# A change to a kernel

A Trainium2 kernel in raw Bass for eight cores. Each change is traced through the code before it is run; then its result is given, and at the end why.

## The inputs

From the reference program:

~~~python
D_MODEL = 1024
BATCH = 4
SEQ = 4096
DEPTH = 1
N_MEM = 256
CONV_WIDTH = D_MODEL
CONV_K = 3
POOL_WINDOWS = (2, 4, 8, 16)
POOL_GROUPS = len(POOL_WINDOWS)
POOL_WIDTH = D_MODEL
POOL_GROUP_DIM = POOL_WIDTH // POOL_GROUPS
X_HEADS = 4
X_HEAD_DIM = D_MODEL // X_HEADS
X_WIDTH = X_HEADS * X_HEAD_DIM
N_BRANCH = 3
D_FF = ((8 * D_MODEL // 3 + 255) // 256) * 256
EPS = 1e-6
IN_SPLITS = (CONV_WIDTH, CONV_WIDTH, CONV_WIDTH, POOL_WIDTH, X_WIDTH, D_MODEL, D_MODEL, D_MODEL)
D_IN = sum(IN_SPLITS)
kernel_name = "hybrid_gated_conv_pool_memxattn_block"
def setup_inputs(seed: int = 0) -> dict:
    key = jax.random.key(seed)
    ks = jax.random.split(key, 20)
    f32 = jnp.float32
    L = DEPTH
    def nrm(k, shape, fan_in):
        return jax.random.normal(k, shape, f32) * (fan_in ** -0.5)
    def gain(k, shape):
        return 1.0 + 0.05 * jax.random.normal(k, shape, f32)
    return {
        "x": jax.random.normal(ks[0], (BATCH, SEQ, D_MODEL), f32),
        "mem": jax.random.normal(ks[1], (BATCH, N_MEM, D_MODEL), f32),
        "norm_mix": gain(ks[2], (L, D_MODEL)),
        "w_in": nrm(ks[3], (L, D_MODEL, D_IN), D_MODEL),
        "conv_w": nrm(ks[4], (L, CONV_K, CONV_WIDTH), CONV_K),
        "w_conv_out": nrm(ks[5], (L, CONV_WIDTH, D_MODEL), CONV_WIDTH),
        "w_pool": nrm(ks[6], (L, POOL_GROUPS, POOL_GROUP_DIM, POOL_GROUP_DIM), POOL_GROUP_DIM),
        "pool_scale": gain(ks[7], (L, POOL_WIDTH)),
        "norm_mem": gain(ks[8], (L, D_MODEL)),
        "w_kv": nrm(ks[9], (L, D_MODEL, 2 * X_WIDTH), D_MODEL),
        "w_xattn_out": nrm(ks[10], (L, X_WIDTH, D_MODEL), X_WIDTH),
        "w_out": nrm(ks[11], (L, D_MODEL, D_MODEL), D_MODEL),
        "norm_ffn": gain(ks[12], (L, D_MODEL)),
        "w_gate": nrm(ks[13], (L, D_MODEL, D_FF), D_MODEL),
        "w_up": nrm(ks[14], (L, D_MODEL, D_FF), D_MODEL),
        "w_down": nrm(ks[15], (L, D_FF, D_MODEL), D_FF),
        "norm_final": gain(ks[16], (D_MODEL,)),
    }
~~~

## The kernel

This version passes the check below. Parts that the changes do not touch are left out, as marked.

~~~python
import numpy as np
import concourse.bass as bass
import concourse.mybir as mybir
from concourse.bass_utils import run_bass_kernel_spmd
F32 = mybir.dt.float32
BF16 = mybir.dt.bfloat16
AF = mybir.ActivationFunctionType
ALU = mybir.AluOpType
AX = mybir.AxisListType
P = 128
D = 1024
KC = 8
# ... lines 13 to 19 stand in the diff
DIN = 8192
DFF = 2816
NF = DFF // P
NMEM = 256
SW = 2048
RING = 12
# ... lines 26 to 34 stand in the diff
    def __init__(self, nc, known):
        self.nc, self.known = nc, known
        self.handles, self.count, self.over = {}, {}, {}
    def handle(self, sem):
        if sem not in self.handles:
            self.handles[sem] = self.nc.alloc_semaphore(sem)
        return self.handles[sem]
    def done(self, sem, *steps, by=1):
        self.count[sem] = self.count.get(sem, 0) + by
        for s in steps:
            assert s not in self.over, s
            self.over[s] = (sem, self.count[sem])
        return self.handle(sem), by
    def dma(self, sem, *steps):
        return self.done(sem, *steps, by=16)
    def at(self, *step):
        sem, value = self.known["over"][step] if self.known else ("counting", 1)
        return self.handle(sem), value
class Engine:
    def __init__(self, engine):
        self.engine, self.passed = engine, {}
    def wait_ge(self, sem, value):
        if self.passed.get(sem.name, 0) < value:
            self.passed[sem.name] = value
            self.engine.wait_ge(sem, value)
class Banks:
    def __init__(self):
        self.next, self.base, self.old, self.holder = 0, {}, {}, {}
    def turn(self, n):
        b = self.next
        while b + n > 8:
            b = 0
        self.next = (b + n) % 8
        return b
    def take(self, product, n):
        return self.put(product, self.turn(n), n)
    def put(self, product, b, n):
        self.base[product] = b
        self.old[product] = {self.holder[b + i] for i in range(n) if b + i in self.holder}
        self.holder.update((b + i, product) for i in range(n))
        return b
def ring_places():
    place, before, holder = {}, {}, {}
    turn, kept = 0, set()
# ... lines 79 to 87 left out
    def conv(hf, g):
        new(*[("in", hf, o, g) for o in (C_A, U_A, B_A)])
# ... lines 90 to 114 left out
    kept.update(place[("td", n)] for n in range(4))
    new(*[("gu", 0, c) for c in range(9, NF)])
    new(*[("as", n) for n in AS])
    new(*[("gu", 1, c) for c in range(NF)])
# ... lines 119 to 125 stand in the diff
W_DOWN = ((0, 2, 22), (11, 2, 40), (3, 2, 24), (14, 2, 42), (7, 2, 32), (18, 2, 36), (9, 2, 34), (20, 2, 38),
          (5, 2, 26), (16, 2, 28), (2, 1, 30), (13, 1, 31))
W_DOWN_AT = {k + i: a + i for k, n, a in W_DOWN for i in range(n)}
W_DOWN_C = (3, 4, 5, 6, 7, 9, 8, 10, 11, 12, 13, 13)
W_DOWN_FREED = (None, None, None, None, 0, 2, 1, 3, 4, 6, 7, 7)
D_GROUPS = ((0, 2), (3, 2), (7, 2), (9, 2), (5, 2), (2, 1))
# ... lines 132 to 138 stand in the diff
STAT.update({("mem", mt): 9 + mt for mt in range(2)})
STAT.update({("b", i): 11 + i for i in range(NT)})
# ... lines 141 to 144 left out
HB_TURN = {user: n for n, user in enumerate(HB_USERS)}
TMP_OF = {("y", 0, i): t for i, t in enumerate((5, 1, 6, 4, 0, 5, 1, 6))}
TMP_OF.update({("y", 1, i): t for i, t in enumerate((5, 4, 0, 1, 6, 5, 4, 0))})
PLACE, BEFORE = ring_places()
BANKS_C = ((2, 0, 4), (4, 2, 0), (0, 4, 2), (2, 0, 4), (0, 2, 4), (2, 4, 0), (4, 0, 2), (0, 2, 4))
BANKS_M = tuple(((2, 4, 0), (4, 0, 2), (0, 2, 4))[j % 3] for j in range(8))
ROLES = ((0, 1, 5, 4, 6), (0, 4, 5, 1, 6))
def emit(nc, known):
    steps = Steps(nc, known)
    done, dma, at = steps.done, steps.dma, steps.at
    banks = Banks()
    def din(name, shape):
        return nc.dram_tensor(name, list(shape), F32, kind="ExternalInput")
    x_d = din("x", (HALO + 2 * TM, D))
    mem_d = din("mem", (NMEM, D))
    gains_d = din("gains", (4, P, D))
# ... lines 161 to 181 left out
    HA = sb("hA", (P, KC, HC), BF16)
    AR = sb("arena", (P, 44 * 1024), BF16)
    T = [sb("tmp%d" % i, (P, TH), F32) for i in range(7)]
    gBs = [sb("gB%d" % i, (P, D), F32) for i in range(2)]
# ... lines 186 to 191 left out
    sm = sb("smx", (P, 48), F32)
# ... lines 193 to 196 left out
    def atoms(a0, n):
        return AR[:, a0 * 1024:(a0 + n) * 1024]
    def eight(a0):
        return atoms(a0, 8).rearrange("p (k t) -> p k t", k=8)
    zT, PT, mT, HB = eight(0), eight(8), eight(16), eight(24)
# ... lines 202 to 216 left out
    def bank(b, n=1):
        return PS[:, b * 512:(b + n) * 512]
    def of(product, n=2):
        return bank(banks.base[product], n)
    def quarter(product, q):
        return PS[:, banks.base[product] * 512 + q * 256:banks.base[product] * 512 + (q + 1) * 256]
# ... lines 223 to 229 stand in the diff
        return rg(slot, kc * 256 + c0, kc * 256 + c0 + P)
    def h_view(hf, kc, a, n):
        return HA[:, kc, TOK0 + a:TOK0 + a + n] if hf == 0 else HB[:, kc, a:a + n]
    def c_tile(i):
        return HA[:, :, TOK0 + i * P:TOK0 + (i + 1) * P]
    def hbt(user):
        return hb[HB_TURN[user] % 4]
    def hb_sem(user):
        return "hb%d_transposed" % (HB_TURN[user] % 4)
    def hb_last(user):
        return HB_USERS[HB_TURN[user] - 4]
    def st(norm, which, n=1, rows=P):
# ... lines 242 to 248 left out
        return small[:, 32 + g * 16: 32 + (g + 1) * 16]
    def ca_of(j):
# ... lines 251 to 258 stand in the diff
        return thirds(product) if hf == 0 else of(product)
    def pool_tiles(w):
        out, src, k = [], 4, 1
        while k < w:
            dst = 5 if src in (4, 6) else 6
            out.append((src, dst, k))
            src, k = dst, 2 * k
# ... lines 266 to 292 left out
    def act_sum(hf, p, n):
        if n == "S2":
# ... lines 295 to 297 left out
        k = (p % 2 * 3 + ("S1", "S3", "S4").index(n)) * KD * P
        return HA[:, :, :].rearrange("p k t -> p (k t)")[:, k:k + KD * P].rearrange("p (k t) -> p k t", k=KD)
# ... lines 300 to 305 stand in the diff
        k = ("T1", "T2", "T3", "T4").index(n)
        if q == "C":
            tile = T[5][:, 0:TM].bitcast(BF16) if 1 <= j < 5 else atoms(38, 2)
        else:
            tile = atoms(32 if q == "X" else 34, 2)
# ... lines 311 to 329 left out
    L, R = slice(0, 512), slice(512, 1024)
    def tensor(engine):
        pe = Engine(engine)
        def room(product, n, b=None):
            b = banks.take(product, n) if b is None else banks.put(product, b, n)
            for old in sorted(banks.old[product], key=str):
                pe.wait_ge(*at("emptied", old))
            return b
        def matmuls(mms):
            ins = None
            for (o, l, r, s0, s1) in mms:
                ins = engine.matmul(o, l, r, start=s0, stop=s1)
# ... lines 342 to 345 left out
        def transposed(product, user, rows, b=None):
            b = room(product, 1, b)
            pt = bank(b).bitcast(BF16).rearrange("p (k t) -> p k t", k=8)
            src = hbt(user)
            ins = None
            for kc in range(KC):
                ins = engine.transpose(pt[:, kc, 0:rows], src[:rows, kc * P:(kc + 1) * P], ident[:rows, :rows])
            return ins
        def tile(i, b=None):
            pe.wait_ge(*at("a normed", i))
            pe.wait_ge(*at("ident"))
            transposed(("tp", i), ("tp", i), HALO if i == 0 else P, b).then_inc(*done("start_ps", ("tp", i)))
        def first_c(j, k):
            off, n = FIRST[k]
            o = PS[:, (3 * j + k) * 512:(3 * j + k) * 512 + n]
            room(("C", 0, j, k), 1, 3 * j + k)
            pe.wait_ge(*at("loaded", ("in", 0, C_A, 0)))
            for i in ((0, 1, 2, 3), (4, 5, 6), (7, 8))[k]:
                pe.wait_ge(*at("h", 0, i))
            matmuls([(o, lw(("in", 0, C_A, 0), kc, j * P), h_view(0, kc, off - HALO, n), kc == 0, kc == KC - 1)
# ... lines 366 to 372 stand in the diff
                                 view(kc, i * step - off, step), kc == 0, kc == KC - 1) for kc in kcs for i in range(n)])
            if between is None:
# ... lines 375 to 378 left out
        def project(kind, hf, j, slot, sem, history=False, between=None, at_bank=None):
            pe.wait_ge(*at("loaded", slot))
            for i in range(NT):
                pe.wait_ge(*at("h", hf, i + 1 if hf == 0 else i))
            over_tokens((kind, hf, j), slot, j % 2, lambda kc, a, n: h_view(hf, kc, a, n), history, between, at_bank).then_inc(
                *done(sem, (kind, hf, j), *([("used", slot)] if j % 2 else [])))
        def mem_tiles(mt):
            pe.wait_ge(*at("mem normed", mt))
# ... lines 387 to 393 stand in the diff
                    pe.wait_ge(*at("loaded", ("kv", 4 * v + 2 * hlf + g)))
                matmuls([(PS[:, b * 512 + q * 256:b * 512 + (q + 1) * 256],
                          lw(("kv", 4 * v + 2 * hlf + q // 2), kc, (q % 2) * P), memT[:, kc, :], kc == 0, kc == KC - 1)
                         for q in range(4) for kc in range(KC)]).then_inc(
                    *done("fold_ps", ("kv", v, hlf), *[("used", ("kv", 4 * v + 2 * hlf + g)) for g in range(2)]))
        def a_fold():
            for n in range(8):
                h, hlf = n // 2, n % 2
                b = room(("afold", n), 2)
                pe.wait_ge(*at("kT", 1))
                pe.wait_ge(*at("loaded", ("qT", h)))
                matmuls([(PS[:, b * 512 + q * 256:b * 512 + (q + 1) * 256],
# ... lines 406 to 414 stand in the diff
            else:
                pe.wait_ge(*at("vT", 1))
            mms = []
            for q in range(4):
                kc = hlf * 4 + q
                o = PS[:, b * 512 + q * 256:b * 512 + (q + 1) * 256]
                for c2 in range(2):
                    if which == 0:
                        l, r = rg(slot, c2 * D + kc * P, c2 * D + (kc + 1) * P), wpool[:, g, c2, :]
                    else:
                        h, mc = kc // 2, kc % 2
                        l = vT[:, 2 * h + c2, mc * P:(mc + 1) * P]
                        r = rg(slot, (2 * h + c2) * 256, (2 * h + c2 + 1) * 256)
                    mms.append((o, l, r, c2 == 0, c2 == 1))
            matmuls(mms).then_inc(*done("fold_ps", ("fold", g, which, hlf), *([("used", slot)] if hlf else [])))
        def score(hf, i):
            b = room(("score", hf, i), 2, BANKS_C[4 + i // 2][(1, 0)[i % 2]] if hf else None)
            if hf == 0:
                pe.wait_ge(*at("A", 6))
                pe.wait_ge(*at("A", 7))
            else:
                pe.wait_ge(*at("A back"))
                pe.wait_ge(*at("h", 1, i))
# ... lines 438 to 443 stand in the diff
                project("PC", hf, j, ("PC", hf, g), "merge_ps", hf == 0)
            project("Ga", hf, j, ("in", hf, G_A, g), "merge_ps")
# ... lines 446 to 460 left out
        def pair_product(q, name, j, bk, w, x, first, *used):
            ins = None
            for k in range(4):
                ins = engine.matmul(bank(bk), w(k), x(k), start=first and k == 0, stop=k == 3, skip_group_check=True)
# ... lines 465 to 476 left out
        def pair_begin(q, j):
            even = pair_slots(q, j // 2)[0]
# ... lines 479 to 489 left out
        def pair_middle(q, j):
            even, odd = pair_slots(q, j // 2)
# ... lines 492 to 507 left out
        def merge_pairs(j):
# ... lines 509 to 516 left out
            over_tokens(("co", 1, j), ("co", 1, g), j % 2, lambda kc, a, n: zT[:, kc, a:a + n], False,
                        at_bank=BANKS_M[j][2]).then_inc(
# ... lines 519 to 523 left out
            over_tokens(("VO", 1, j), ("VO", 1, g), j % 2, lambda kc, a, n: V_PT[1][:, kc, a:a + n], False,
                        at_bank=BANKS_M[j][0]).then_inc(
# ... lines 526 to 535 left out
        def product(name, hf, c, bk, w, x, first, *used):
            ins = None
            for k in range(4):
                ins = engine.matmul(bank(bk), w(k), x(k), start=first and k == 0, stop=k == 3, skip_group_check=True)
# ... lines 540 to 574 left out
        def down_product(hf, p, name, bk, x, w, first, *used):
            ins = None
            for m in range(KD):
                if (name, p, m) == ("P1", 0, 5):
                    last_product(hf, NF - 1)
                ins = engine.matmul(bank(bk), x[:, m, :], w(m), start=first and m == 0, stop=m == KD - 1,
                                    skip_group_check=True)
# ... lines 582 to 639 left out
        for nb in range(2):
# ... lines 641 to 664 left out
        banks.next = 7
        for jj in range(2):
            project("U", 0, jj, ("in", 0, U_A, 0), "conv_ps", True)
            project("B", 0, jj, ("in", 0, B_A, 0), "conv_ps")
            if jj == 0:
# ... lines 670 to 699 stand in the diff
                for which in range(2):
                    for hlf in range(2):
                        fold(j // 2 + 1, which, hlf)
        for j in range(8):
# ... lines 704 to 713 left out
            project("B", 1, j, ("in", 1, B_A, j // 2), "conv_ps", between=(lambda: pair_end("C", 3)) if j == 3 else None,
                    at_bank=BANKS_C[j][0 if j < 3 else 2])
# ... lines 716 to 721 left out
        for hf in range(2):
# ... lines 723 to 733 left out
    def scalar(engine):
        act = Engine(engine)
        def fn(out, in_, func, **kw):
            return engine.activation(out=out, in_=in_, func=func, **kw)
# ... lines 738 to 742 left out
        def a_squares(i):
            src, rows = a_source(i)
# ... lines 745 to 808 left out
        def keep_kv(v):
            dst, name = ((kT, "kT"), (vT, "vT"))[v]
            for hlf in range(2):
                act.wait_ge(*at("kv", v, hlf))
                fn(dst[:, hlf * 4:(hlf + 1) * 4, :].rearrange("p k t -> p (k t)"), of(("kv", v, hlf)), AF.Copy).then_inc(
                    *done("take_act", (name, hlf), ("emptied", ("kv", v, hlf))))
        def softmax(hf, i):
            ex, c = T[5 + i % 2], (i % 4) * 12
            act.wait_ge(*at("maximum", hf, i))
            if i >= 2:
                act.wait_ge(*at("probabilities", hf, i - 2))
            elif hf == 1:
                act.wait_ge(*(at("CU", 1, 3) if i else at("CP4", 4)))
            else:
                act.wait_ge(*at("a normed", 0))
            for h in range(4):
# ... lines 825 to 830 stand in the diff
            if BEFORE[slot]:
                act.wait_ge(*at("used", BEFORE[slot]))
                if BEFORE[slot][0] in ("PC", "VO"):
                    act.wait_ge(*at("stored", BEFORE[slot]))
            fn(rg(slot, 0, 1024), of(("fold", g, which, 0)), AF.Copy).then_inc(
# ... lines 836 to 850 stand in the diff
                    fn(mT[:, 0:4, (n // 2) * 256:(n // 2 + 1) * 256], of(("afold", n)).rearrange("p (k m) -> p k m", k=4),
                       AF.Copy, scale=1.0 / 16.0).then_inc(*done("take_act", ("A", n), ("emptied", ("afold", n))))
            if j == 4:
                keep_kv(1)
        def gate(kind, hf, j, tile):
            act.wait_ge(*at(kind, hf, j))
            fn(T[tile][:, 0:TM], of((kind, hf, j)), AF.Sigmoid).then_inc(
                *done("gate_act", (kind + " gate", hf, j), ("emptied", (kind, hf, j))))
        def b_squares(i):
            act.wait_ge(*at("b", i))
            act.wait_ge(*at(*hb_last(("h", 1, i))))
            fn(hbt(("h", 1, i))[:, :], xb(i), AF.Square, accum_out=st(("b", i), 0)).then_inc(
# ... lines 863 to 866 left out
        def gate_a(hf, j):
            if j >= 1:
                act.wait_ge(*at("A merged", hf, j - 1))
            else:
                act.wait_ge(*at("CU", hf, 6))
            gate("Ga", hf, j, 0)
# ... lines 873 to 879 stand in the diff
        def merge_chunk(j):
            if j == 7:
# ... lines 882 to 1013 left out
        def gate_up(hf, c):
            kept = T[roles(hf, c)[0]]
# ... lines 1016 to 1087 left out
        for hf in range(2):
# ... lines 1089 to 1093 left out
    def vector(engine):
        dve = Engine(engine)
        def tt(out, in0, in1, op):
            return engine.tensor_tensor(out=out, in0=in0, in1=in1, op=op)
        def scaled(dst, src, norm, gi, rows=P):
            return engine.scalar_tensor_tensor(out=dst, in0=src, scalar=st(norm, 2, 1, rows), in1=gBs[gi][:rows, :],
                                               op0=ALU.mult, op1=ALU.mult)
        def a_norm(i):
            src, rows = a_source(i)
# ... lines 1103 to 1110 left out
        def a_take(i):
            dve.wait_ge(*at("tp", i))
            pt = bank(banks.base[("tp", i)]).bitcast(BF16).rearrange("p (k t) -> p k t", k=8)
            dst, src = (HA[:, :, TOK0 - HALO:TOK0], pt[:, :, 0:HALO]) if i == 0 else (c_tile(i - 1), pt)
# ... lines 1115 to 1117 left out
        for nb in range(2):
            dve.wait_ge(*at("gain", nb))
            engine.tensor_copy(out=gBs[0][:, nb * 512:(nb + 1) * 512], in_=bank(banks.base[("gain", nb)])).then_inc(
                *done("take_dve", ("first gain", nb), ("emptied", ("gain", nb))))
# ... lines 1122 to 1161 left out
                tt(T[1][:, HALO:TH], pair_odd_tile("C", j), ca_of(j)[:, HALO:TH], ALU.mult).then_inc(
                    *done("conv_dve", ("CU", 1, j)))
# ... lines 1164 to 1195 left out
        def maximum(hf, i):
            c = (i % 4) * 12
            dve.wait_ge(*at("score", hf, i))
            if i >= 4:
                dve.wait_ge(*at("exp", hf, i - 4))
            engine.tensor_reduce(out=sm[:, c:c + 4], in_=of(("score", hf, i)).rearrange("p (h m) -> p h m", h=4),
                                 axis=AX.X, op=ALU.max, negate=True).then_inc(*done("soft_dve", ("maximum", hf, i)))
        def probabilities(hf, i):
            c, ex, user = (i % 4) * 12, T[5 + i % 2], ("pt", hf, i)
            dve.wait_ge(*at("exp", hf, i))
            engine.reciprocal(out=sm[:, c + 8:c + 12], in_=sm[:, c + 4:c + 8]).then_inc(*done("soft_dve", ("1/sum", hf, i)))
            dve.wait_ge(*at("1/sum", hf, i))
            dve.wait_ge(*at(*hb_last(user)))
# ... lines 1209 to 1214 stand in the diff
            if BEFORE[slot]:
                dve.wait_ge(*at("used", BEFORE[slot]))
                if BEFORE[slot][0] in ("PC", "VO"):
                    dve.wait_ge(*at("stored", BEFORE[slot]))
            dve.wait_ge(*at("folded 0", g, which))
# ... lines 1220 to 1238 stand in the diff
                    engine.tensor_scalar(out=mT[:, 4:8, (n // 2) * 256:(n // 2 + 1) * 256],
# ... lines 1240 to 1245 stand in the diff
            out = {m: h_sums[m].rearrange("p (k t) -> p k t", k=4)[:, :, c] for m in h_sums}
            for i in (2 * part, 2 * part + 1, 2 * part + 4, 2 * part + 5):
                dve.wait_ge(*at("h", 1, i))
            for which in range(2):
                dve.wait_ge(*at("fold", 3, which, 1))
            tt(out["S1"], x21, x22, ALU.add).then_inc(*done("sum_dve", ("h S1", part)))
            tt(out["S3"], x11, x21, ALU.subtract).then_inc(*done("sum_dve", ("h S3", part)))
            dve.wait_ge(*at("h S1", part))
            tt(out["S2"], out["S1"], x11, ALU.subtract).then_inc(*done("sum_dve", ("h S2", part)))
            dve.wait_ge(*at("h S2", part))
            tt(out["S4"], x12, out["S2"], ALU.subtract).then_inc(*done("sum_dve", ("h sums", part)))
        def pair_sums(q, j):
            even, odd = pair_slots(q, j // 2)
# ... lines 1259 to 1281 left out
        def pair_odd(q, j, k):
            out, kept = pair_odd_tile(q, j), pair_kept(q)
# ... lines 1284 to 1363 left out
        def pooled(hf, j):
# ... lines 1365 to 1372 left out
            ins = engine.scalar_tensor_tensor(out=po[:, 0:TM], in0=T[last][:, HALO:TH], scalar=1.0 / w, in1=up[:, HALO:TH],
                                              op0=ALU.mult, op1=ALU.subtract)
            if hf == 0:
# ... lines 1376 to 1380 left out
                ins = tt(po[:, 0:16], tmp16[:, :], up[:, HALO:HALO + 16], ALU.subtract)
            ins.then_inc(*done("merge_dve", ("pooled", hf, j)))
            return po
        def x_sums(hf, p):
# ... lines 1385 to 1390 left out
            tt(x_sum("S1", p), x21, x22, ALU.add)
            tt(x_sum("S3", p), x11, x21, ALU.subtract).then_inc(*done("sum_dve", ("x sums taken", hf, p)))
            dve.wait_ge(*at("x sums taken", hf, p))
# ... lines 1394 to 1400 stand in the diff
            dve.wait_ge(*at("o", hf, i))
            dve.wait_ge(*at("o x", hf, i))
            x1 = x1_home(i) if hf else xb(i)
            tt(x1, of(("o", hf, i)), x1, ALU.add).then_inc(*done("res_dve", ("x1", hf, i), ("emptied", ("o", hf, i))))
        def norm2(user, name, src):
            dve.wait_ge(*at("root", *name))
            engine.reciprocal(out=st(name, 2), in_=st(name, 1)).then_inc(*done("norm_dve", ("rstd",) + name))
            dve.wait_ge(*at("rstd", *name))
            dve.wait_ge(*at("third gain"))
            scaled(hbt(user)[:, :], src, name, 0).then_inc(*done("norm_dve", ("normed",) + name))
# ... lines 1411 to 1510 left out
        def up_1(hf, c):
            kept, up = roles(hf, c)[:2]
# ... lines 1513 to 1518 left out
        def up_2(hf, c):
            kept, up = roles(hf, c)[:2]
# ... lines 1521 to 1676 left out
        for hf in range(2):
# ... lines 1678 to 1686 left out
    def gpsimd(engine):
        pool = Engine(engine)
        def load(slot, src):
            old = BEFORE[slot]
# ... lines 1691 to 1702 left out
        engine.dma_start(out=ident[:, :], in_=ident_d.ap()).then_inc(*dma("ident_loaded", ("ident",)))
# ... lines 1704 to 1716 left out
        engine.dma_start(out=atoms(42, 2), in_=w_pool_d.ap()).then_inc(*dma("wpool_loaded", ("wpool",)))
# ... lines 1718 to 1758 left out
    def sync(engine):
        sp = Engine(engine)
# ... lines 1761 to 1764 left out
        engine.dma_start(out=grow, in_=gains_d[0, 0:1, :]).then_inc(*dma("grow_loaded", ("grow",)))
        engine.dma_start(out=T[6][0:HALO, 0:D], in_=x_d[0:HALO, :]).then_inc(*dma("x0_loaded", ("x", 0)))
        for i in range(NT):
            engine.dma_start(out=xs(i), in_=x_rows(i)).then_inc(*dma("x%d_loaded" % (i + 1), ("x", i + 1)))
        engine.dma_start(out=small[:, :], in_=small_d.ap()).then_inc(*dma("small_loaded", ("small",)))
        engine.dma_start(out=gBs[1][:, :], in_=gains_d[1]).then_inc(*dma("gain1_loaded", ("second gain",)))
        for mt in range(2):
            engine.dma_start(out=xb(2 + mt), in_=mem_d[mt * P:(mt + 1) * P, :]).then_inc(
                *dma("xb%d_loaded" % (2 + mt), ("mem", mt)))
        sp.wait_ge(*at("A", 6))
        sp.wait_ge(*at("A", 7))
# ... lines 1776 to 1783 stand in the diff
        def store_fold(g, which):
            slot, scr = (("PC", "VO")[which], 0, g), (pc_scr, vo_scr)[which]
            sp.wait_ge(*at("loaded", slot))
            engine.dma_start(out=scr[g], in_=rg(slot, 0, SW)).then_inc(
                *dma("%s%d_stored" % (slot[0], g), ("stored", slot)))
        def load_b(i):
            if i in (2, 3):
                sp.wait_ge(*at("mem normed", i - 2))
            if i >= 4:
                sp.wait_ge(*at("b normed", i - 4))
            engine.dma_start(out=xb(i), in_=x_rows(NT + i)).then_inc(*dma("xb%d_loaded" % (i % 4), ("b", i)))
        def load_o(hf, i):
# ... lines 1796 to 1801 left out
            else:
                sp.wait_ge(*at("x1 stored", 0, i - 4 if hf == 0 else i + 4))
                sp.wait_ge(*at("normed", "o", i - 4 if hf == 0 else i + 4))
                if hf == 1 and i != 2:
                    sp.wait_ge(*{0: at("XP4", 7), 1: at("AP4", 7), 3: at("A odd 2", 7)}[i])
            engine.dma_start(out=x1_home(i) if hf else xb(i), in_=x_rows(hf * NT + i)).then_inc(
                *dma(x1_sem(hf, i) + "_loaded", ("o x", hf, i)))
        def store_x1(hf, i):
            sp.wait_ge(*at("x1", hf, i))
            engine.dma_start(out=x1_scr[hf, i], in_=x1_home(i) if hf else xb(i)).then_inc(
                *dma(x1_sem(hf, i) + "_stored", ("x1 stored", hf, i)))
        def keep_c(i):
# ... lines 1814 to 1830 stand in the diff
                for i in (first, first + 1):
                    sp.wait_ge(*at("b normed", i))
                    if i >= 1:
                        sp.wait_ge(*at("h", 1, i - 1))
                    transpose(("h", 1, i), HB[:, :, i * P:(i + 1) * P])
                if first < 4:
                    sp.wait_ge(*at("h", 1, first + 1))
                    for i in (first + 4, first + 5):
                        load_b(i)
# ... lines 1840 to 1845 stand in the diff
                store_fold(j // 2 + 1, 0)
                store_fold(j // 2 + 1, 1)
        sp.wait_ge(*at("VO", 0, 7))
        sp.wait_ge(*at("A stored"))
        engine.dma_start(out=atoms(8, 8), in_=a_scr.ap()).then_inc(*dma("a_loaded", ("A back",)))
        for i in range(NT + 2):
            if i >= 2:
                sp.wait_ge(*at("normed", "o", i - 2))
# ... lines 1854 to 1915 left out
        for hf in range(2):
# ... lines 1917 to 1933 left out
def _host_inputs(inputs):
    f = lambda a: np.ascontiguousarray(np.asarray(a, dtype=np.float32))
    x = f(inputs["x"])
    mem = f(inputs["mem"])
    B, S, _ = x.shape
# ... lines 1939 to 1987 left out
    in_maps, (B, S) = _host_inputs(inputs)
# ... lines 1989 to 1997 left out
~~~

## The check

Each version is built for the chip and then run in the instruction-level simulator with its race detector on. The run must end, and the outputs must be finite and agree with the reference within bounds. A version can fail by a data race, a semaphore race, a deadlock, NaN or inf, wrong values, a read of memory that it has not written, or a refusal by the build. The simulator fills memory that was never written with NaN and refuses most reads of bytes that still belong to an earlier tile.

## Change 1, to the kernel above

~~~diff
--- before.py
+++ after.py
@@ -13,7 +13,7 @@
 TM = 1024
 HALO = 20
 TH = TM + HALO
-B3 = TH // 3
+CU_BEFORE = 2
 TOK0 = 32
 HC = TOK0 + TM
 NT = TM // P
@@ -26,9 +26,12 @@
 EPS = 1e-6
 N_CORES = 8
 B_A, C_A, U_A, G_A, G_P, G_X = 0, 1, 2, 5, 6, 7
-FIRST = ((0, HALO + 3 * P), (HALO + 3 * P, 3 * P), (HALO + 6 * P, 2 * P))
+FIRST = ((HALO - CU_BEFORE, CU_BEFORE + 3 * P), (HALO + 3 * P, 3 * P), (HALO + 6 * P, 2 * P))
 LASTB = ((512, 512), (0, 512))
 CO = (0, 4, 1, 5, 2, 6, 3, 7)
+def before_first(kind, j):
+    reach = (2 << j // 2) - 1 if kind == "PC" else CU_BEFORE
+    return -(-(TM + reach) // 3) * 3 - TM
 XS = ("S1", "S2", "S3")
 AS = ("S1", "S4", "S3")
 class Steps:
@@ -119,7 +122,7 @@
     return place, before
 def hb_users():
     users = [("tp", i) for i in range(NT + 1)] + [("tpm", mt) for mt in range(2)]
-    users += [("pt", 0, i) for i in range(NT)] + [("h", 1, i) for i in range(NT)]
+    users += [("pt", 0, i) for i in CO] + [("h", 1, i) for i in range(NT)]
     users += [("c", 0, i) for i in range(NT)] + [("pt", 1, i) for i in range(NT)]
     return users + [("x1 kept", i) for i in range(NT)]
 KD = NF // 2
@@ -132,7 +135,7 @@
 D_STEPS = [(g, n) for g in range(6) for n in ("T3", "T2", "T4", "T1")]
 D_AT = {**{c: 1 for c in range(6, 12)}, **{c: 2 for c in range(12, NF - 1)}}
 X1_SQUARES = {4: (0, 1), 5: (2, 3), 6: (4, 5), 7: (6, 7)}
-X1_ROOT = {5: 0, 7: 1}
+X1_ROOT = {5: 0, 8: 1}
 X1_SCALED = {5: (0, 1), **{c: (c - 4,) for c in range(6, 12)}}
 NST = 56
 STAT = {("a", i): i for i in range(NT + 1)}
@@ -223,7 +226,8 @@
     def part(product, n):
         return PS[:, banks.base[product] * 512:banks.base[product] * 512 + n]
     def thirds(product):
-        return of(product, 3).rearrange("p (n c) -> p n c", n=3)[:, :, 0:B3]
+        step = (TM + before_first(product[0], product[2])) // 3
+        return of(product, 3).rearrange("p (n c) -> p n c", n=3)[:, :, 0:step]
     def rg(slot, a, b):
         return ring[:, PLACE[slot], a:b]
     def lw(slot, kc, c0):
@@ -251,8 +255,8 @@
         return T[0 if j % 2 == 0 else 3]
     def a_source(i):
         return (T[6][0:HALO, 0:D], HALO) if i == 0 else (xs(i - 1), P)
-    def lo_of(hf):
-        return 0 if hf == 0 else HALO
+    def lo_of(hf, kind="C", j=0):
+        return HALO - before_first(kind, j) if hf == 0 else HALO
     def like(ap, hf):
         return ap.rearrange("p (n c) -> p n c", n=3) if hf == 0 else ap
     def projected(product, hf):
@@ -300,6 +304,13 @@
     scrap = gBs[0]
     h_sums = {"S1": atoms(40, 2), "S2": atoms(42, 2), "S3": wx[1], "S4": wx[0]}
     pair_sets = {"C": ((1, C_A), (1, U_A)), "X": ((1, G_X), None), "A": ((1, G_A), (1, G_P))}
+    KO = gBs[1][:, :]
+    a_sums = {"T2": atoms(32, 2), "T3": atoms(34, 2), "T4": atoms(36, 2), "T1": atoms(38, 2)}
+    first_sums = {"S1": atoms(24, 2), "S2": atoms(26, 2), "S3": atoms(28, 2), "S4": atoms(30, 2)}
+    def a_block(kh, nb):
+        return mT[:, kh * 4:(kh + 1) * 4, nb * 512:(nb + 1) * 512]
+    def first_block(tk, kh):
+        return HA[:, kh * 4:(kh + 1) * 4, TOK0 + tk * 512:TOK0 + (tk + 1) * 512]
     def pair_slots(q, g):
         return tuple(("PC", 1, g) if p is None else ("in",) + p + (g,) for p in pair_sets[q])
     def pair_sum(q, j, n):
@@ -366,7 +377,8 @@
                      for kc in range(KC)]).then_inc(
                 *done("conv_ps", ("C", 0, j, k), *([("used", ("in", 0, C_A, 0))] if (j, k) == (1, 2) else [])))
         def over_tokens(product, slot, jj, view, history, between=None, at_bank=None):
-            n, step, off = (3, B3, HALO) if history else (2, 512, 0)
+            off = before_first(product[0], product[2]) if history else 0
+            n, step = (3, (TM + off) // 3) if history else (2, 512)
             b = room(product, n, at_bank)
             def steps_of(kcs):
                 return matmuls([(PS[:, (b + i) * 512:(b + i) * 512 + step], lw(slot, kc, jj * P),
@@ -387,7 +399,7 @@
             transposed(("tpm", mt), ("tpm", mt), P).then_inc(*done("start_ps", ("tpm", mt)))
         def kv(v):
             for hlf in range(2):
-                b = room(("kv", v, hlf), 2)
+                b = room(("kv", v, hlf), 2, 4 * hlf if v else None)
                 for mt in range(2):
                     pe.wait_ge(*at("memT", mt))
                 for g in range(2):
@@ -406,9 +418,9 @@
                           rg(("qT", h), dc * D + (hlf * 4 + q) * P, dc * D + (hlf * 4 + q + 1) * P), kT[:, 2 * h + dc, :],
                           dc == 0, dc == 1) for q in range(4) for dc in range(2)]).then_inc(
                     *done("fold_ps", ("afold", n), *([("used", ("qT", h))] if hlf else [])))
-        def fold(g, which, hlf):
+        def fold(g, which, hlf, at_bank=None):
             slot = ("pT", g) if which == 0 else ("xo", g)
-            b = room(("fold", g, which, hlf), 2)
+            b = room(("fold", g, which, hlf), 2, at_bank)
             pe.wait_ge(*at("loaded", slot))
             if which == 0:
                 pe.wait_ge(*at("wpool"))
@@ -438,6 +450,46 @@
             matmuls([(bank(b + hp), h_view(hf, kc, i * P, P), V_A[hf][:, kc, hp * 512:(hp + 1) * 512],
                       kc == 0, kc == KC - 1) for kc in range(KC) for hp in range(2)]).then_inc(
                 *done("score_ps", ("score", hf, i)))
+        def score_product(name, p, bk, x, w, first):
+            ins = None
+            for k in range(4):
+                ins = engine.matmul(bank(bk), x(k), w(k), start=first and k == 0, stop=k == 3, skip_group_check=True)
+            ins.then_inc(*done("score_ps", ("s" + name, p)))
+        def score_x(tk, kh, p):
+            return lambda k: h_view(0, kh * 4 + k, (tk * 4 + p) * P, P)
+        def score_sum(n, p):
+            return lambda k: first_sums[n][:, k * 512 + p * P:k * 512 + (p + 1) * P]
+        def score_a(kh, nb):
+            return lambda k: a_block(kh, nb)[:, k, :]
+        def score_t(n):
+            return lambda k: a_sums[n][:, k * 512:(k + 1) * 512]
+        def scores_begin(p):
+            b = 4 + p % 2 * 2
+            room(("s even", p), 1, b)
+            banks.put(("s seeded", p), b + 1, 1)
+            pe.wait_ge(*at("A", 6))
+            pe.wait_ge(*at("A", 7))
+            score_product("P1", p, b, score_x(0, 0, p), score_a(0, 0), True)
+            o = room(("s odd", p), 1, 3)
+            pe.wait_ge(*at("a T1"))
+            pe.wait_ge(*at("first S1"))
+            score_product("P5", p, o, score_sum("S1", p), score_t("T1"), True)
+        def scores_middle(p):
+            b, o = banks.base[("s even", p)], banks.base[("s odd", p)]
+            pe.wait_ge(*at("sP1 copied", p))
+            pe.wait_ge(*at("a T2"))
+            pe.wait_ge(*at("first S2"))
+            score_product("P6", p, b + 1, score_sum("S2", p), score_t("T2"), False)
+            score_product("P2", p, b, score_x(0, 1, p), score_a(1, 0), False)
+            pe.wait_ge(*at("sP5 kept", p))
+            pe.wait_ge(*at("first S4"))
+            score_product("P3", p, o, score_sum("S4", p), score_a(1, 1), False)
+            pe.wait_ge(*at("sP1+P6 kept", p))
+            score_product("P7", p, b + 1, score_sum("S3", p), score_t("T3"), False)
+        def scores_end(p):
+            pe.wait_ge(*at("s odd 2", p))
+            pe.wait_ge(*at("a T4"))
+            score_product("P4", p, banks.base[("s seeded", p)], score_x(1, 1, p), score_t("T4"), False)
         def merge_chunk(hf, j):
             g = j // 2
             if j == 7:
@@ -670,30 +722,29 @@
                 mem_tiles(0)
                 mem_tiles(1)
         kv(0)
-        def conv(hf, j, a=None, b=None, c=None):
-            g = j // 2
-            project("C", hf, j, ("in", hf, C_A, g), "conv_ps", hf == 0)
+        def conv(j, a=None, b=None):
+            g, plan = j // 2, (None, None, None) if j < 4 else (0, 0, 2)
+            project("C", 0, j, ("in", 0, C_A, g), "conv_ps", True, at_bank=plan[0])
             if a:
                 a()
-            project("U", hf, j, ("in", hf, U_A, g), "conv_ps", hf == 0)
+            project("U", 0, j, ("in", 0, U_A, g), "conv_ps", True, at_bank=plan[1])
             if b:
                 b()
-            project("B", hf, j, ("in", hf, B_A, g), "conv_ps")
-            if c:
-                c()
-        conv(0, 2)
+            project("B", 0, j, ("in", 0, B_A, g), "conv_ps", at_bank=plan[2])
+        conv(2)
         a_fold()
-        conv(0, 3)
+        conv(3)
         for j in range(4, 8):
-            k = 2 * (j - 4)
-            def ahead(j=j, k=k):
+            def middle(j=j):
                 if j >= 6:
-                    fold(0, j - 6, 0)
-                    fold(0, j - 6, 1)
-                score(0, k)
-            conv(0, j, a=ahead, c=lambda k=k: score(0, k + 1))
+                    fold(0, j - 6, 0, 6 - j % 2 * 2)
+                    fold(0, j - 6, 1, 0)
+                scores_middle(j - 4)
+            scores_begin(j - 4)
+            conv(j, middle, lambda j=j: scores_end(j - 4))
             if j == 4:
                 kv(1)
+        banks.next = 0
         for j in range(8):
             merge_chunk(0, j)
             if j in (0, 2, 4):
@@ -825,6 +876,34 @@
                 ins = fn(ex[:, h * 256:(h + 1) * 256], quarter(("score", hf, i), h), AF.Exp, bias=sm[:, c + h:c + h + 1],
                          scale=1.0, accum_out=sm[:, c + 4 + h:c + 5 + h])
             ins.then_inc(*done("exp_act", ("exp", hf, i), ("emptied", ("score", hf, i))))
+        def scores_keep(p):
+            b = banks.base[("s even", p)]
+            act.wait_ge(*at("sP1", p))
+            for old in sorted(banks.old[("s seeded", p)], key=str):
+                act.wait_ge(*at("emptied", old))
+            fn(bank(b + 1), bank(b), AF.Copy).then_inc(*done("pair_act", ("sP1 copied", p)))
+            act.wait_ge(*at("sP5", p))
+            act.wait_ge(*(at("exp", 0, p - 1) if p else at("mem normed", 1)))
+            fn(KO[:, R], of(("s odd", p), 1), AF.Copy).then_inc(*done("pair_act", ("sP5 kept", p)))
+        def scores_keep_2(p):
+            act.wait_ge(*at("sP6", p))
+            fn(KO[:, L], of(("s seeded", p), 1), AF.Copy).then_inc(*done("pair_act", ("sP1+P6 kept", p)))
+        def exponentials(p, odd):
+            c = p % 2 * 24
+            act.wait_ge(*at("maximum", 0, p, odd))
+            if p:
+                act.wait_ge(*at("probabilities", 0, p + 3))
+            else:
+                act.wait_ge(*at("a normed", 0))
+            for n in range(4):
+                t, h = n // 2, n % 2 + 2 * odd
+                src = KO[:, n * 256:(n + 1) * 256] if odd else quarter(("s even", p), n)
+                ins = fn(T[5 + t][:, h * 256:(h + 1) * 256], src, AF.Exp, bias=sm[:, c + 4 * odd + n:c + 4 * odd + n + 1],
+                         scale=1.0, accum_out=sm[:, c + 8 + 4 * odd + n:c + 9 + 4 * odd + n])
+            if odd:
+                ins.then_inc(*done("exp_act", ("exp", 0, p, 1)))
+            else:
+                ins.then_inc(*done("exp_act", ("exp", 0, p), ("emptied", ("s even", p)), ("emptied", ("s seeded", p))))
         def fold0(g, which):
             act.wait_ge(*at("fold", g, which, 0))
             slot = (("PC", "VO")[which], 0, g)
@@ -836,15 +915,18 @@
                 *done("take_act", ("folded 0", g, which), ("emptied", ("fold", g, which, 0))))
         keep_kv(0)
         for j in range(2, 8):
+            if j >= 4:
+                scores_keep(j - 4)
             keep_c(0, j)
+            if j >= 6:
+                fold0(0, j - 6)
             if j >= 4:
-                if j >= 6:
-                    fold0(0, j - 6)
-                softmax(0, 2 * (j - 4))
+                scores_keep_2(j - 4)
+                exponentials(j - 4, 1)
             tap0(0, j)
+            if j >= 4:
+                exponentials(j - 4, 0)
             keep_b(j)
-            if j >= 4:
-                softmax(0, 2 * (j - 4) + 1)
             if j == 2:
                 for n in range(0, 8, 2):
                     act.wait_ge(*at("afold", n))
@@ -873,7 +955,7 @@
         def keep_pooled(j):
             act.wait_ge(*(at("pooled", 0, j - 1) if j else at("z", 0, 7)))
             act.wait_ge(*at("PC", 0, j))
-            fn(like(T[4][:, lo_of(0):TH], 0), projected(("PC", 0, j), 0), AF.Copy).then_inc(
+            fn(like(T[4][:, lo_of(0, "PC", j):TH], 0), projected(("PC", 0, j), 0), AF.Copy).then_inc(
                 *done("gate_act", ("up", 0, j), ("emptied", ("PC", 0, j))))
             act.wait_ge(*at("up", 0, j))
             fn(ust[:, j, :], T[4][:, TH - 16:TH], AF.Copy).then_inc(*done("gate_act", ("up stash", j)))
@@ -1209,6 +1291,72 @@
             tt(hbt(user).rearrange("p (h m) -> p h m", h=4), ex[:, 0:D].rearrange("p (h m) -> p h m", h=4),
                sm[:, c + 8:c + 12].unsqueeze(2).broadcast_to((P, 4, 256)), ALU.mult).then_inc(
                 *done("soft_dve", ("probabilities", hf, i)))
+        def a_sum(n):
+            out = a_sums[n].rearrange("p (k t) -> p k t", k=4)
+            t1, t2 = [a_sums[m].rearrange("p (k t) -> p k t", k=4) for m in ("T1", "T2")]
+            if n == "T3":
+                for m in range(8):
+                    dve.wait_ge(*at("A", m))
+                a, b = a_block(1, 1), a_block(0, 1)
+            elif n == "T1":
+                a, b = a_block(0, 1), a_block(0, 0)
+            elif n == "T2":
+                dve.wait_ge(*at("a T1"))
+                a, b = a_block(1, 1), t1
+            else:
+                dve.wait_ge(*at("a T2"))
+                a, b = a_block(1, 0), t2
+            tt(out, a, b, ALU.subtract).then_inc(*done("sum_dve", ("a " + n,)))
+        def first_sum(n):
+            out, s1, s2 = [first_sums[m].rearrange("p (k t) -> p k t", k=4) for m in (n, "S1", "S2")]
+            if n == "S1":
+                for i in range(1, NT + 1):
+                    dve.wait_ge(*at("h", 0, i))
+                a, b = first_block(1, 0), first_block(1, 1)
+            elif n == "S3":
+                a, b = first_block(0, 0), first_block(1, 0)
+            elif n == "S2":
+                dve.wait_ge(*at("first S1"))
+                a, b = s1, first_block(0, 0)
+            else:
+                dve.wait_ge(*at("first S2"))
+                a, b = first_block(0, 1), s2
+            tt(out, a, b, ALU.add if n == "S1" else ALU.subtract).then_inc(*done("sum_dve", ("first " + n,)))
+        def scores_odd(p):
+            c = p % 2 * 24
+            dve.wait_ge(*at("sP3", p))
+            dve.wait_ge(*at("sP1+P6 kept", p))
+            tt(KO[:, L], of(("s odd", p), 1), KO[:, L], ALU.add).then_inc(
+                *done("pair_dve", ("s odd 1", p), ("emptied", ("s odd", p))))
+            dve.wait_ge(*at("sP7", p))
+            dve.wait_ge(*at("sP5 kept", p))
+            tt(KO[:, R], of(("s seeded", p), 1), KO[:, R], ALU.add).then_inc(*done("pair_dve", ("s odd 2", p)))
+            dve.wait_ge(*at("s odd 1", p))
+            dve.wait_ge(*at("s odd 2", p))
+            engine.tensor_reduce(out=sm[:, c + 4:c + 8], in_=KO.rearrange("p (n m) -> p n m", n=4), axis=AX.X, op=ALU.max,
+                                 negate=True).then_inc(*done("soft_dve", ("maximum", 0, p, 1)))
+        def scores_even(p):
+            c = p % 2 * 24
+            dve.wait_ge(*at("sP2", p))
+            dve.wait_ge(*at("sP4", p))
+            engine.tensor_reduce(out=sm[:, c:c + 4], in_=of(("s even", p)).rearrange("p (n m) -> p n m", n=4), axis=AX.X,
+                                 op=ALU.max, negate=True).then_inc(*done("soft_dve", ("maximum", 0, p, 0)))
+        def pair_probabilities(p):
+            c = p % 2 * 24
+            dve.wait_ge(*at("exp", 0, p))
+            dve.wait_ge(*at("exp", 0, p, 1))
+            engine.reciprocal(out=sm[:, c + 16:c + 24], in_=sm[:, c + 8:c + 16]).then_inc(
+                *done("soft_dve", ("1/sum", 0, p)))
+            dve.wait_ge(*at("1/sum", 0, p))
+            for t in range(2):
+                user = ("pt", 0, p + 4 * t)
+                dve.wait_ge(*at(*hb_last(user)))
+                for o in range(2):
+                    ins = tt(hbt(user)[:, o * 512:(o + 1) * 512].rearrange("p (h m) -> p h m", h=2),
+                             T[5 + t][:, o * 512:(o + 1) * 512].rearrange("p (h m) -> p h m", h=2),
+                             sm[:, c + 16 + 4 * o + 2 * t:c + 18 + 4 * o + 2 * t].unsqueeze(2).broadcast_to((P, 2, 256)),
+                             ALU.mult)
+                ins.then_inc(*done("soft_dve", ("probabilities", 0, p + 4 * t)))
         def fold1(g, which):
             slot = (("PC", "VO")[which], 0, g)
             dve.wait_ge(*at("fold", g, which, 1))
@@ -1220,19 +1368,26 @@
             engine.tensor_copy(out=rg(slot, 1024, 2048), in_=of(("fold", g, which, 1))).then_inc(
                 *done("take_dve", ("loaded", slot), ("emptied", ("fold", g, which, 1))))
         for j in range(2, 8):
+            if j == 2:
+                first_sum("S1")
+                first_sum("S3")
+            if j == 3:
+                a_sum("T3")
+                a_sum("T1")
+            if j >= 6:
+                fold1(0, j - 6)
             if j >= 4:
-                k = 2 * (j - 4)
-                if j >= 6:
-                    fold1(0, j - 6)
-                if k:
-                    probabilities(0, k - 1)
-                maximum(0, k)
+                scores_odd(j - 4)
             c_times_u(0, j)
+            if j >= 4:
+                scores_even(j - 4)
             taps(0, j)
             times_b(0, j)
             if j >= 4:
-                maximum(0, k + 1)
-                probabilities(0, k)
+                pair_probabilities(j - 4)
+            if j == 3:
+                a_sum("T2")
+                a_sum("T4")
             if j == 2:
                 for n in range(1, 8, 2):
                     dve.wait_ge(*at("afold", n))
@@ -1240,6 +1395,8 @@
                                          in0=of(("afold", n)).rearrange("p (k m) -> p k m", k=4),
                                          scalar1=1.0 / 16.0, scalar2=None, op0=ALU.mult).then_inc(
                         *done("take_dve", ("A", n), ("emptied", ("afold", n))))
+                first_sum("S2")
+                first_sum("S4")
         def h_sum(part):
             c = slice(part * 256, part * 256 + 256)
             x11, x12, x21, x22 = [h_block(tk, kh)[:, :, c] for tk in range(2) for kh in range(2)]
@@ -1394,7 +1551,6 @@
             tt(x_sum("S2", p), x_sum("S1", p), x11, ALU.subtract).then_inc(*done("sum_dve", ("x S2", hf, p)))
             dve.wait_ge(*at("x S2", hf, p))
             tt(x21, x12, x_sum("S2", p), ALU.subtract).then_inc(*done("sum_dve", ("x sums", hf, p)))
-        probabilities(0, 7)
         for j in range(8):
             merge_chunk(0, j)
         def o_add(hf, i):
@@ -1776,8 +1932,9 @@
         engine.dma_start(out=a_scr.ap(), in_=atoms(16, 8)).then_inc(*dma("a_stored", ("A stored",)))
         def turn_probabilities(hf, i):
             sp.wait_ge(*at("probabilities", hf, i))
-            if i >= 1:
-                sp.wait_ge(*at("pt", hf, i - 1))
+            before = CO.index(i) - 1 if hf == 0 else i - 1
+            if before >= 0:
+                sp.wait_ge(*at("pt", hf, CO[before] if hf == 0 else before))
             if hf == 1:
                 sp.wait_ge(*at("o", 0, NT - 1))
             transpose(("pt", hf, i), V_PT[hf][:, :, i * P:(i + 1) * P])
@@ -1814,17 +1971,18 @@
             sp.wait_ge(*at("normed", "x1", i))
             user = ("x1 kept", i)
             engine.dma_start(out=c_scr[i], in_=hbt(user)[:, :]).then_inc(*dma(hb_sem(user), user))
-        for i in range(7):
-            if i == 3:
-                for n in range(4):
-                    load_b(n)
-                sp.wait_ge(*at("mem normed", 1))
-                engine.dma_start(out=gBs[1][:, :], in_=gains_d[3]).then_inc(*dma("gain1_loaded", ("fourth gain",)))
+        for n, i in enumerate(CO):
+            if n == 4:
                 store_fold(0, 0)
-            if i == 5:
+            if n == 6:
                 store_fold(0, 1)
+                sp.wait_ge(*at("sP7", 3))
+                load_b(0)
+                load_b(1)
             turn_probabilities(0, i)
-        turn_probabilities(0, 7)
+        sp.wait_ge(*at("sP4", 3))
+        load_b(2)
+        load_b(3)
         for j in range(8):
             if j in (2, 3, 5, 6):
                 first = {2: 0, 3: 2, 5: 4, 6: 6}[j]
@@ -1840,6 +1998,8 @@
             if j == 6:
                 sp.wait_ge(*at("b normed", 7))
                 engine.dma_start(out=gBs[0][:, :], in_=gains_d[2]).then_inc(*dma("gain0_loaded", ("third gain",)))
+                sp.wait_ge(*at("exp", 0, 3, 1))
+                engine.dma_start(out=gBs[1][:, :], in_=gains_d[3]).then_inc(*dma("gain1_loaded", ("fourth gain",)))
                 for i in range(3):
                     load_o(0, i)
             if j in (0, 2, 4):
~~~

### Trace

1. Hunks in diff order.
 - Constants: `B3` goes, `CU_BEFORE = 2`; `FIRST[0]` becomes (18, 386); `before_first` is added.
 - `hb_users`: `("pt", 0, i)` follows `CO`. `X1_ROOT` key 7 becomes 8.
 - `thirds`, `lo_of`, `over_tokens`: history width now depends on kind and j.
 - New views: `KO` (gBs[1]), `a_sums` (atoms 32-39), `first_sums` (atoms 24-31).
 - PE: `kv` and `fold` take fixed banks; `score_product`, `scores_begin/middle/end` are added; `conv` is rewritten with banks 0-3; `banks.next = 0`.
 - ACT: `scores_keep`, `scores_keep_2`, `exponentials` replace `softmax(0, ...)`; `keep_pooled` is narrowed.
 - DVE: `a_sum`, `first_sum`, `scores_odd`, `scores_even`, `pair_probabilities` replace half 0's maxima and probabilities.
 - SP: the transposes follow `CO`; `load_b(0..3)` and the fourth gain move later.

2. History widths. C and U: reach 2, 1026 = 3*342, off 2. PC: j=0 gives 2, j=2 gives 1029 (off 5), j=4 gives 1032 (off 8), j=6 gives 1041 (off 17). Every off is at most 20 and every step at most 347. `thirds` uses the same step, and `TH - lo_of(0)` is 1026, divisible by three. `first_c` reads `h_view(0, kc, -2, 386)`, inside the halo. Windows of 2, 4, 8 and 16 need 1, 3, 7 and 15 earlier columns, which are covered. The body of `pooled` is left out, so its column ranges cannot be checked.

3. Is the algebra right? S1=x21+x22, S2=S1-x11, S3=x11-x21, S4=x12-S2; T1=a12-a11, T2=a22-T1, T3=a22-a12, T4=a21-T2. Even bank: P1+P2, tokens p, heads 0-1. Seeded bank: P1+P6+P7+P4, tokens p+4, heads 0-1. KO L: P5+P3+(P1+P6), tokens p, heads 2-3. KO R: P5+(P1+P6+P7), tokens p+4, heads 2-3. `exponentials` uses `t, h = n // 2, n % 2 + 2 * odd`, which matches. `sm` runs to 24+24=48, its full width. The algebra holds if each accumulation really adds.

4. Engine order for p=2 (j=6). PE: P1, P5, C, the folds, P6, P2, P3, P7, U, P4, B. ACT: copy of P1, P5 to KO R, `keep_c`, `fold0`, KO L, odd exponentials, `tap0`, even exponentials, `keep_b`. DVE: `fold1`, `scores_odd`, C*U, `scores_even`, taps, B product, probabilities. `fold1` needs the second fold, which needs C emptied, which `keep_c` does before `fold0`. P4 waits for `s odd 2`, which needs only P7 and P5. U waits for fold 1's release, given before `scores_odd`. No cycle shows.

5. Bank collisions. P2 goes to bank b after `sP1 copied`; P6 to b+1 after the same; P3 to bank 3 after `sP5 kept`; P7 after `sP1+P6 kept`; P4 after `s odd 2`. `banks.put(("s seeded", p), ...)` makes PE wait on nothing itself, but the first writer, ACT, waits for `banks.old` and PE waits for ACT. Engine accesses to these banks are ordered.

6. KO reuse. Before writing R, ACT waits `at("exp", 0, p - 1)`, after the odd exponentials, and L follows it. The odd maximum was already waited for by those exponentials. For p=0 the wait is `mem normed` 1. The fourth gain now waits `("exp", 0, 3, 1)`. T[5] and T[6] are guarded by `probabilities 0 p+3`, the last of pair p-1. The hb turns match: DVE makes p, then p+4, the order of `CO`. These close.

7. Seeding: does P6 add to P1? ACT executes `fn(bank(b + 1), bank(b), AF.Copy)`, then P6 is issued with `first` False, hence start False. The Trainium skill's PSUM page states that ScalarE writes neither set nor clear the written bits, that a start matmul clears the bits of the whole bank it touches, and that a later matmul without start adds where a bit is set and overwrites where it is clear. So all 512 bits of bank b+1 must be set by its previous TensorE user.

8. Banks by hand. `banks.next = 7`. U 0 at 0-2, B 0 at 3-4, mem tiles 5 and 6, U 1 at 0-2 (7+3 exceeds 8), B 1 at 3-4. kv(0): 5-6, then 0-1. conv(2): C 2-4, U 5-7, B 0-1. a_fold: 2-3, 4-5, 6-7, 0-1, twice; next is 2. conv(3): C 2-4, U 5-7, B 0-1. So before p=0, bank 5 was last used by U of j=3, as was bank 7 before p=1.

9. That U runs `kc == 0` start into each of three banks with step 342. Its start clears the whole bank's bits and its matmuls set columns 0-341 only. Columns 342-511 of banks 5 and 7 are left clear. C and U of j=4 and 5 are pinned at 0-2 and B at 2-3, so they do not restore them. Hence at p=0, P6 adds P1 in columns 0-341 and replaces it in 342-511; p=1 does the same in bank 7.

10. p=2 uses 4 and 5, last held by `kv(1)` half 1. In each bank two quarters of 256 columns are computed in sequence, each with its own start. The second quarter's start clears the first quarter's bits, so bank 5 has columns 0-255 clear. p=3 uses 6 and 7, last held by `fold(0, 0, 0, 6)`, which has the same two-quarter shape. P6 loses P1 there in columns 0-255.

11. Does a later term repair it? P7 and P4 add onto what P6 left, since P6 set the bits. KO L copies the damaged P1+P6, and KO R takes it with P7. So P1 is missing from part of three of the four score blocks, for every p. The seeds are finite, so nothing becomes NaN. P1 is a product over half the contraction, so the softmax inputs change at leading order.

12. The operands are otherwise legal: score outputs are 512 fp32 columns, one bank; DVE takes one PSUM input per `tt`; GpSimd is not added. The homes of `memT`, `kT` and `vT` are in left-out lines, so their distance from atoms 24-39 is not decided here.

13. Weighing. Ordering, banks and algebra close. The seeded accumulation into banks whose previous products left clear bits happens on every schedule and raises no error. The forecast is finite, wrong attention scores in the first half. The remaining doubt is how closely the simulator applies the whole-bank clearing and how wide the bounds are.

Verdict before the run: it gives wrong values (chance of passing: 27 in 100).

### Result

The version passed the check.

## Why change 1 passed

A near version deadlocked:

~~~text
DeadlockException: Deadlock detected!
simulate(): machine quiescent with 5 timeline(s) still parked — deadlock:
  Core 0: PE waits for ACT, ACT waits for DVE, DVE waits for PE.
  Core 0: PE is stuck at I-661 (EventSemaphore, just before kernel.py:352): exp_act (Sem125) is 1 and must be >= 2. ACT I-6148 (Activation, kernel.py:789) would add 1, but comes 6 instructions after I-6142, where ACT is stuck; 14 more instructions would add to it.
[cut]
~~~

From that version to this one (the hunks that bear on the fault; 2 others are left out):

~~~diff
--- before.py
+++ after.py
@@ -465,5 +465,5 @@
             return lambda k: a_sums[n][:, k * 512:(k + 1) * 512]
         def scores_begin(p):
-            b = banks.turn(2)
+            b = 4 + p % 2 * 2
             room(("s even", p), 1, b)
             banks.put(("s seeded", p), b + 1, 1)
@@ -471,5 +471,5 @@
             pe.wait_ge(*at("A", 7))
             score_product("P1", p, b, score_x(0, 0, p), score_a(0, 0), True)
-            o = room(("s odd", p), 1)
+            o = room(("s odd", p), 1, 3)
             pe.wait_ge(*at("a T1"))
             pe.wait_ge(*at("first S1"))
@@ -723,28 +723,27 @@
                 mem_tiles(1)
         kv(0)
-        def conv(hf, j, a=None, b=None, c=None):
-            g = j // 2
-            project("C", hf, j, ("in", hf, C_A, g), "conv_ps", hf == 0)
+        def conv(j, a=None, b=None):
+            g, plan = j // 2, (None, None, None) if j < 4 else (0, 0, 2)
+            project("C", 0, j, ("in", 0, C_A, g), "conv_ps", True, at_bank=plan[0])
             if a:
                 a()
-            project("U", hf, j, ("in", hf, U_A, g), "conv_ps", hf == 0)
+            project("U", 0, j, ("in", 0, U_A, g), "conv_ps", True, at_bank=plan[1])
             if b:
                 b()
-            project("B", hf, j, ("in", hf, B_A, g), "conv_ps")
-            if c:
-                c()
-        conv(0, 2)
+            project("B", 0, j, ("in", 0, B_A, g), "conv_ps", at_bank=plan[2])
+        conv(2)
         a_fold()
-        conv(0, 3)
+        conv(3)
         for j in range(4, 8):
             def middle(j=j):
                 if j >= 6:
-                    fold(0, j - 6, 0)
-                    fold(0, j - 6, 1)
+                    fold(0, j - 6, 0, 6 - j % 2 * 2)
+                    fold(0, j - 6, 1, 0)
                 scores_middle(j - 4)
             scores_begin(j - 4)
-            conv(0, j, a=middle, b=lambda j=j: scores_end(j - 4))
+            conv(j, middle, lambda j=j: scores_end(j - 4))
             if j == 4:
                 kv(1)
+        banks.next = 0
         for j in range(8):
             merge_chunk(0, j)
~~~

What breaks is the bank order around U. In the near version `b = banks.turn(2)` and the odd product's `room` rotate. By count, p=0 takes even 2, seeded 3 and odd 4, C takes 5-7, and U takes 0-2. U then needs bank 2 emptied, which only the even exponentials of p=0 release. That is the second `exp_act` increment, matching "is 1 and must be >= 2".

Those exponentials need `sP4`, which PE issues after U. On ACT they also stand behind `tap0`, whose body is left out; ACT likely waits there for the C*U product, and DVE for U in `c_times_u`, also left out. The ring closes without those bodies: the even exponentials wait for a maximum that DVE takes only after `sP4`. Its engines are those of the reported ring: PE waits for ACT, ACT for DVE, DVE for PE.

Here `plan` puts C and U at 0-2 and B at 2-3, `o = room(("s odd", p), 1, 3)` holds the odd bank, and `b = 4 + p % 2 * 2` keeps the even and seeded scores in 4-7. U therefore waits only for releases ACT and DVE reach earlier. For bank 3, B needs `s odd 1`, which DVE issues before C*U.

The rule comes from the code and the message: a product must not need a bank whose release depends on a product issued later on the same queue.

The run does not explain the written bits. By the Trainium skill's PSUM page, P6 should overwrite part of P1. The pass does not say whether that loss occurred in the simulator: either its bits are cleared over less than the page's whole bank, or the bounds absorbed the loss. Chip behaviour: not run.

The trace in hindsight. Steps 7 to 11 led to the wrong forecast. Their bank counts recount correctly: bank 5 before p=0 and bank 7 before p=1 were last used by U of j=3, 342 columns wide. Step 7's "So all 512 bits of bank b+1 must be set" follows from the page; what was not checked is whether this check applies that rule and would refuse the loss that step 11 derives from it. The skill page supports it for trn2 silicon. The printed code shows neither the simulator's clearing extent nor the bounds, and step 13 named both as doubts but still let the page's rule decide; what proved wrong is its forecast, "finite, wrong attention scores in the first half", as a prediction of a failed check. The passing version still has these lines, so the concern remains open for the chip.

Step 4 ran only p=2 and did not compare U's banks with the live score banks. Running p=0 against `plan`, `b = 4 + p % 2 * 2` and bank 3 would have shown why P4 may safely follow U.

To carry over. When score products are interleaved with projections on one PE queue, list for each projection's banks who empties them, and check that this release needs no product issued later on PE. Do not take a simulator pass as settling a written-bits concern from the skill page for the chip.
